# A change to a kernel

A Trainium2 kernel in raw Bass. Each change is traced through the code before it is run; then its result is given, and at the end why.

## The inputs

From the reference program:

~~~python
D_MODEL = 1024
BATCH = 1
SEQ = 512
DEPTH = 1
N_MIXERS = 3
NORM_EPS = 1e-6
RW_HEAD = 64
RW_HEADS = D_MODEL // RW_HEAD
RW_WIDTH = RW_HEADS * RW_HEAD
RW_DECAY_RANK = 64
RW_AAA_RANK = 64
RW_VRES_RANK = 32
RW_GN_EPS = 64e-5
SSD_EXPAND = 2
SSD_WIDTH = SSD_EXPAND * D_MODEL
SSD_HEAD = 64
SSD_HEADS = SSD_WIDTH // SSD_HEAD
SSD_GROUPS = 8
SSD_STATE = 128
SSD_CONV = 4
SSD_CHUNK = 128
SSD_CONV_DIM = SSD_WIDTH + 2 * SSD_GROUPS * SSD_STATE
SB_HEAD = 64
SB_HEADS = D_MODEL // SB_HEAD
SB_WIDTH = SB_HEADS * SB_HEAD
SB_BLOCK = 128
SB_SCALE = 1.0 / math.sqrt(SB_HEAD)
CTX_LEN = 256
GRID_W = 64
F_WIDTH = D_MODEL // 2
F_GROUPS = 4
F_GROUP_DIM = F_WIDTH // F_GROUPS
HEAD_DIM = 64
NA_WIDTH = D_MODEL - F_WIDTH
NA_HEADS = NA_WIDTH // HEAD_DIM
MIX_WIDTH = F_WIDTH + NA_WIDTH
IN_COLS = 2 * F_WIDTH + 4 * NA_WIDTH
WIN_ROWS_MAX = 8
WIN_COLS = 16
EPS = 1e-6
NEG_INF = -1e30
_drawn_inputs = setup_inputs
def setup_inputs(seed=0):
    out = dict(first_inputs(seed))
    for name, value in second_inputs(seed + 1).items():
        if name != "x":
            out[name + "_2"] = value
    return out
def setup_inputs(seed=0):
    import zlib
    import numpy as np
    out = dict(_drawn_inputs(seed))
    spreads = {}
    factors = {'l0_w_up': 5.234,
     'l0_k_k': 3.035,
     'l0_gn_b': 8.0,
     'norm_g_2': 7.303,
     'b_ada_2': 3.648,
     'q_norm_g_2': 8.0,
     'k_norm_g_2': 8.0,
     'rel_bias_2': 46.808}
    for name, (base, spread) in spreads.items():
        noise = np.random.default_rng([zlib.crc32(name.encode()), seed]).standard_normal(out[name].shape)
        drawn = base * np.exp(spread * noise) if base else spread * noise
        out[name] = __import__('jax').numpy.asarray(drawn.astype(out[name].dtype))
    for name, factor in factors.items():
        out[name] = (out[name] * factor).astype(out[name].dtype)
    return out
~~~

## The kernel

This version passes the check below. Parts that the changes do not touch are left out, as marked.

~~~python
import math
from contextlib import ExitStack
import numpy as np
import concourse.bass as bass
from concourse import mybir
T, D, P = 512, 1024, 128
KT, NT = D // P, T // P
PAIRS, HEADS, HD = 8, 16, 64
BLK = 16
LEVELS = 2
CH, NE = 64, T // 64
BATCHES, UNITS = 4, 16
# ... lines 13 to 16 left out
CTX, NAH, GW, GH = 256, 8, 64, 8
# ... lines 18 to 75 left out
def rwkv_then_grid_block(nc, x, vecs, consts, dft_t, near, w_in, w_up, a_up, w_out,
# ... lines 77 to 79 left out
    MUL, ADD, SUB, MAX = ALU.mult, ALU.add, ALU.subtract, ALU.max
    stack = ExitStack()
    with stack:
        def sem(name):
            return stack.enter_context(nc.semaphore(name))
# ... lines 85 to 115 left out
        ident, heads1, gram_mask = con("ident"), con("heads"), con("gram")
        sm = Room(0, SMALL_W)
        def small(w):
            at = sm.at
            sm.at += w
            assert sm.at <= SMALL_W
            return SMALL[:, at:at + w]
# ... lines 123 to 126 left out
        MID = small(16)
        GST = small(64 * 3)
        SILT = small(32)
        MODS = small(48).rearrange("p (c k) -> p c k", k=2)
        GSC = small(16).rearrange("p (c k) -> p c k", k=2)
        CST = small(8)
        MXN = small(32)
        SUMS = small(80)
        HVEC = small(2 * KT)
        NKA = small(KT)
        MXN2 = small(4)
        U256 = small(4)
        base = (fixed.at + 7) // 8 * 8
        roomA = Room(base, END)
        AR = roomA.take(8192).rearrange("p (s c t) -> p s c t", s=2, c=KT)
# ... lines 142 to 146 left out
        V = V_.rearrange("p (t n) -> p t n", t=NT)
# ... lines 148 to 150 left out
        HT = HT_.rearrange("p (c t) -> p c t", c=KT)
        b0 = roomA.at
        DX = roomA.take(4096).rearrange("p (c t) -> p c t", c=KT)
        XI = [roomA.take(4096).rearrange("p (c t) -> p c t", c=KT) for _ in range(2)]
        GT = XI[1]
        as_mix = lambda at: arena[:, at:at + 4096].rearrange("p (c t) -> p c t", c=KT)
        MIXES = [None, None, XI[1], as_mix(v_at), XI[0], DX]
        XHI, XLO = [{m: [rounded(f"{n}{m}_{c}", at + c * T, T) for c in range(KT)] for m, at in places}
# ... lines 159 to 164 left out
        UPS = roomA.take(1024)
        side = [slice(HD * i, HD * i + HD) for i in range(2)]
        SIGW, CSUM, E2, KMOD = [roomA.take(512) for _ in range(4)]
        SQ2 = [roomA.take(512) for _ in range(2)]
        root_b = roomA.take(520)
# ... lines 170 to 175 stand in the diff
        XST = arena[:, xi0:xi0 + 2048].rearrange("p (b s c e n) -> p b s c e n", b=2, s=2, c=4, e=NE)
        LTB = [a.rearrange("p (q a b) -> p q a b", q=2, a=BLK) for a in (ltb[:, 0:512], ltb[:, 512:1024])]
        XO = arena[:, xi0 + 2560:xi0 + 3584].rearrange("p (q s a b) -> p q s a b", q=2, s=2, a=BLK)
        XTMP = arena[:, xi0 + 3584:xi0 + 4096]
        SQ = arena[:, xi0 + 3072:xi0 + 4096]
# ... lines 181 to 194 left out
        YG = [y.rearrange("p (c t) -> p c t", c=KT) for y in YT]
# ... lines 196 to 205 left out
        XN = xn_flat.rearrange("p (t n) -> p t n", t=NT)
# ... lines 207 to 211 left out
        XR = arena[:, xr_at:xr_at + 4096].rearrange("p (t n) -> p t n", t=NT)
# ... lines 213 to 218 left out
        GATE = gate_flat.rearrange("p (c t) -> p c t", c=8)
        CX = gate_flat[:, 0:2048].rearrange("p (t n) -> p t n", t=2)
        CNT = gate_flat[:, 2048:4096].rearrange("p (c t) -> p c t", c=KT)
        CNJ = gate_flat[:, 2048:3072]
        X1 = arena[:, b0:b0 + 4096].rearrange("p (t n) -> p t n", t=NT)
        dhi = Room(b0 + 4096, END)
        VP = dhi.take(7 * 512).rearrange("p (t n) -> p t n", t=7)
# ... lines 226 to 234 left out
        BM = dhi.take(3 * NAH * WIN).rearrange("p (v h n) -> p v h n", v=3, h=NAH)
# ... lines 236 to 244 left out
        DTMP = [dhi.take(512) for _ in range(2)]
        DROOT = [GX[:, 0:512], dlo.take(512)]
        datt = Room(pr, END)
        PB = [datt.take(512) for _ in range(4)]
        PT = [datt.take(512) for _ in range(4)]
        RGATE = GX[:, 0:512].rearrange("p (c n) -> p c n", c=4)
        RSUM = GX[:, 512:1024]
        FIN = DROOT[1]
        bank_full = [sem(f"bank_full{b}") for b in range(8)]
        bank_free = [sem(f"bank_free{b}") for b in range(8)]
        weights_here = [sem(f"weights_here{s}") for s in range(3)]
        consts_rest = sem("consts_rest")
        consts_here, ups_here, x_again, ctx_here, rel_here, wx_here = [
            sem(n) for n in ("consts_here", "ups_here", "x_again", "ctx_here", "rel_here", "wx_here")]
        x_here = [sem(f"x_here{t}") for t in range(NT)]
# ... lines 260 to 265 stand in the diff
        csum_ready, decays_ready, a_ready, kmod_ready, rk_ready, kappa_ready, bonus_done = [
            sem(n) for n in ("csum_ready", "decays_ready", "a_ready", "kmod_ready", "rk_ready", "kappa_ready",
                             "bonus_done")]
        xn_rounded, xn_split, weights_split_d = sem("xn_rounded"), sem("xn_split"), sem("weights_split_d")
        mx_rounded, mx_split, mx_split_d, w2_rounded, w2_split = [
            sem(n) for n in ("mx_rounded", "mx_split", "mx_split_d", "w2_rounded", "w2_split")]
        weights_rounded, weights_split, mix_rough, mix_rounded = [
            sem(n) for n in ("weights_rounded", "weights_split", "mix_rough", "mix_rounded")]
        vectors_ready, gate_tanh, c_tanh = [sem(n) for n in ("vectors_ready", "gate_tanh", "c_tanh")]
        y_zeroed, ab_ready, inverted, expanded = [sem(n) for n in ("y_zeroed", "ab_ready", "inverted", "expanded")]
        inv_out = sem("inv_out")
        lt_back = [sem(f"lt_back{b}") for b in range(2)]
        lt_out = [sem(f"lt_out{i}") for i in range(2)]
        inv_back = [sem(f"inv_back{b}") for b in range(2)]
        mods_block, pv_done, sums_inverted = sem("mods_block"), sem("pv_done"), sem("sums_inverted")
        sums_spread = sem("sums_spread")
        mods_copied = sem("mods_copied")
        z_ready, y_ready, x_grown, x_added = [[sem(f"{n}{l}") for l in range(LEVELS)] for n in
                                              ("z_ready", "y_ready", "x_grown", "x_added")]
        rhs_ready, values_made, rhs_copied, sa_ready, sa_copied, v_beside, y_made, s_made, s_updated, y_copied = [
            sem(n) for n in ("rhs_ready", "values_made", "rhs_copied", "sa_ready", "sa_copied", "v_beside", "y_made", "s_made",
                             "s_updated", "y_copied")]
        centred, gn_squared, gn_sums, gn_root, y_normed, bv_ready, y_gated = [
            sem(n) for n in ("centred", "gn_squared", "gn_sums", "gn_root", "y_normed", "bv_ready", "y_gated")]
        n2_root, cn_root, cn_ready, xn_ready, mods_ready, pads_ready, gdiag_ready = [
            sem(n) for n in ("n2_root", "cn_root", "cn_ready", "xn_ready", "mods_ready", "pads_ready", "gdiag_ready")]
        qk_squared, qk_done = sem("qk_squared"), sem("qk_done")
        gate2_tanh, bm_ready, masked, out_ready, folded, sines_out = [
            sem(n) for n in ("gate2_tanh", "bm_ready", "masked", "out_ready", "folded", "sines_out")]
# ... lines 295 to 313 left out
        def block_view(n):
            _, k, w = stream[n]
            return WR[n % 3][:, 0:k * w].rearrange("p (k n) -> p k n", k=k)
        class Steps:
            def __init__(self, eng, s):
                self.eng, self.s, self.n = eng, s, 0
            def did(self, ins):
                ins.then_inc(self.s, 1)
# ... lines 322 to 324 left out
            def own(self, ins):
                self.did(ins)
                self.wait()
        where, uses = {}, [0] * 8
        block_key = {}
        def arrived(eng, key):
            b, n = where[key]
            eng.wait_ge(bank_full[b], n)
            return banks[b]
        def free(ins, key):
            ins.then_inc(bank_free[where[key][0]], 1)
        def stored(eng, key):
            b, n = where[key]
            eng.wait_ge(bank_free[b], n)
# ... lines 339 to 349 left out
        V_TILES = (1, 2, 3, 5, 6, 0)
# ... lines 351 to 365 left out
        def _(pe):
            mm = nc.tensor.matmul
# ... lines 368 to 373 left out
            def out_bank(key, b):
                if uses[b]:
                    pe.wait_ge(bank_free[b], uses[b])
                uses[b] += 1
                where[key] = (b, uses[b])
                return banks[b]
            turn = [0]
            def next_bank(key, n=6):
                turn[0] = (turn[0] + 1) % n
                return out_bank(key, turn[0])
            def full(ins, key):
                ins.then_inc(bank_full[where[key][0]], 1)
                block_key[taken[0] - 1] = key
# ... lines 387 to 394 left out
            def split_product(o, w_lo, w_hi, x_lo, x_hi, k):
                wk = slice(k * P, (k + 1) * P)
                mm(o[:, :], w_hi[:, wk], x_hi, start=(k == 0), stop=False)
                mm(o[:, :], w_hi[:, wk], x_lo, start=False, stop=False)
                return mm(o[:, :], w_lo[:, wk], x_hi, start=False, stop=(k == KT - 1))
            def accumulate(o, lhs, rhs, n=KT):
                for k in range(n):
                    last = mm(o, lhs(k), rhs(k), start=(k == 0), stop=(k == n - 1))
                return last
            pe.wait_ge(consts_here, 32)
            pe.wait_ge(x_scaled, NT)
            for c in range(KT):
                o = next_bank(("hT", c))
                for t in range(NT):
                    last = nc.tensor.transpose(o[:, t * P:(t + 1) * P], V[:, t, c * P:(c + 1) * P], ident)
                full(last, ("hT", c))
            w = weights()
            o = next_bank("low")
            pe.wait_ge(low_scaled, 2)
            for k in range(KT):
                pe.wait_ge(dx_ready, k + 1)
                for wk, x in ((w, HT[:, k, 1:T + 1]), (WMU, DX[:, k, :])):
                    for m in range(2):
                        last = mm(o[side[m], :], wk[:, k, 64 * m:64 * m + 64], x, start=(k == 0 and wk is w),
# ... lines 419 to 424 stand in the diff
                    o = next_bank((name, c))
                    for k in range(KT):
                        if c == 0:
                            pe.wait_ge(mixed, KT * (m - 2) + k + 1)
                        last = split_product(o, lo, hi, XLO[m][k][:, :], XHI[m][k][:, :], k)
                    full(last, (name, c))
# ... lines 431 to 438 stand in the diff
            bonus_bank = out_bank("bonus", 7)
            def bonus(c):
                pe.wait_ge(rk_ready, c + 1)
                for e in range(NE):
                    for h in range(2):
                        last = mm(bonus_bank[side[1 - h], e * KT + c:e * KT + c + 1], RKT[side[h], e * CH:(e + 1) * CH],
                                  vec("r_k", c)[side[h], :], start=True, stop=True, skip_group_check=True)
                if c < KT - 1:
                    last.then_inc(bonus_done, 1)
                else:
                    full(last, "bonus")
            def first_l(c):
                pe.wait_ge(ab_ready, c + 1)
                o = [next_bank(("lt", c, h)) for h in range(2)]
                for j in range(NT):
                    at = slice(j * P, (j + 1) * P)
                    for h in range(2):
                        last = mm(o[h][:, at], AB[side[h], c, at], AR[side[h], 0, c, at], start=True, stop=True,
                                  skip_group_check=True)
                        if j == NT - 1:
                            last.then_inc(bank_full[where["lt", c, h][0]], 1)
            for c in range(KT):
                o = [next_bank((name, c)) for name in ("w", "a")]
                for s, name in ((0, "w"), (1, "a")):
                    mm(o[s][:, :], UPS[side[s], c * P:(c + 1) * P], LOW[side[s], :], start=True, stop=True)\
                        .then_inc(bank_full[where[name, c][0]], 1)
# ... lines 465 to 468 left out
                o = next_bank(("v", b, h))
                for i in range(2):
                    t = 2 * h + i
                    last = accumulate(o[:, i * 256:(i + 1) * 256], lambda k: XI[0][:, k, t * P:(t + 1) * P],
                                      lambda k: w[:, k, :])
# ... lines 474 to 479 stand in the diff
            first_l(KT - 1)
            for c in range(KT):
                lo, hi = split_weights()
                o = next_bank(("g", c))
                for k in range(KT):
# ... lines 485 to 487 left out
                full(last, ("g", c))
            pe.wait_ge(kappa_ready, KT)
            def gram(g):
                e, hb = ORDER[g]
                at = slice(e * CH, (e + 1) * CH)
                o = [out_bank(("gram", g, h), 4 + h) for h in range(2)]
                for i in range(4):
                    c = 4 * hb + i
                    for s in range(2):
                        for h in range(2):
                            src = (AB, KB)[s]
                            last = mm(o[h][side[h ^ s], i * P:(i + 1) * P], src[side[h], c, at], AR[side[h], :, c, at],
                                      start=True, stop=True, skip_group_check=True)
                            if i == 3 and s == 1:
                                last.then_inc(bank_full[4 + h], 1)
            def turned(g):
                e, hb = ORDER[g]
                at = slice(e * CH, (e + 1) * CH)
                o = [out_bank(("turn", g, h), 4 + h) for h in range(2)]
                for i in range(4):
                    for s in range(2):
                        for h in range(2):
                            src = (AB, KB)[s]
                            last = mm(o[h][side[h ^ s], i * CH:(i + 1) * CH], src[side[h], 4 * hb + i, at],
                                      ident[side[h], side[h]], start=True, stop=True, skip_group_check=True)
                            if i == 3 and s == 1:
                                last.then_inc(bank_full[4 + h], 1)
            def off_product(g, l):
# ... lines 516 to 523 left out
                for i in range(4):
                    for h in range(2):
                        last = mm(z_out[l][side[h], i, :], GM[g % 4][side[h], h, i, 0:CH],
                                  halves(XS[side[h], g % 4, 0, i, :], BLK << l, 0), start=True, stop=True,
                                  skip_group_check=True)
# ... lines 529 to 532 left out
            def grow(g, l):
                pe.wait_ge(y_ready[l], g + 1)
                for i in range(4):
                    for h in range(2):
                        xt, y = XS[side[h], g % 4, 1, i, :], YL[side[h], l, i, :]
                        if l < LEVELS - 1:
                            mm(corners[l][0][side[h], i, :], xt, halves(y, BLK << l, 0), start=True, stop=True,
                               skip_group_check=True)
                        last = mm(corners[l][1][side[h], i, :], y, halves(xt, BLK << l, 1), start=True, stop=True,
                                  skip_group_check=True)
                last.then_inc(x_grown[l], 1)
            def rhs_values(g, i):
# ... lines 545 to 547 left out
                for h in range(2):
                    k = side[1 - h]
                    last = mm(rhs_out[side[h], i, :], GM[g % 4][k, h, i, 0:CH],
                              VC[k, e, (4 * hb + i) * HD:(4 * hb + i + 1) * HD], start=(i == 0), stop=(e == 0),
                              skip_group_check=True)
# ... lines 553 to 616 left out
            def turn_mods(n):
                pe.wait_ge(mods_copied, n + 1)
                for h in range(2):
                    at = 256 + 4 * n + 2 * h
                    last = mm(banks[MODS_BANK][:, at:at + 2], MROW[:, h * P:(h + 1) * P], con("pick"), start=True, stop=True,
                              skip_group_check=True)
                if n == 11:
                    last.then_inc(bank_full[MODS_BANK], 1)
            def turn_y(j, piece):
# ... lines 626 to 636 left out
                last.then_inc(bank_full[where[name, j, h][0]], 1)
# ... lines 638 to 684 left out
            def project_y(t, h):
# ... lines 686 to 693 left out
                last.then_inc(bank_full[where["o", t, h][0]], 1)
            def turn_x1(t):
                pe.wait_ge(xn_ready, t + 1)
                for h in range(2):
# ... lines 698 to 701 left out
                    last.then_inc(bank_full[where["xT", t, h][0]], 1)
# ... lines 703 to 710 left out
            for h in range(4):
# ... lines 712 to 717 left out
                last.then_inc(bank_full[where["cT", h][0]], 1)
            items = []
            def head_norm(i):
# ... lines 721 to 723 left out
                mm(o[:, 0:n], heads1, DTMP[i % 2][:, 0:n], start=True, stop=True)\
                    .then_inc(bank_full[where["ss", i][0]], 1)
# ... lines 726 to 797 left out
            def scores(p):
# ... lines 799 to 804 left out
                for i in range(2):
                    mm(o[i][:, 0:WIN], q[i], KTP[rows[i], c, qt * P:qt * P + WIN], start=True, stop=True,
                       skip_group_check=True)
                for i in range(2):
                    mm(o[i][:, WIN:WIN + CTX], q[i], CK[rows[i], c, :], start=True, stop=True, skip_group_check=True)\
                        .then_inc(bank_full[where["s", 2 * p + i][0]], 1)
            def turn_probs(n):
# ... lines 812 to 815 left out
                last.then_inc(bank_full[2 + n % 2], 1)
            def take_values(p):
# ... lines 818 to 826 left out
                for i in range(4):
                    t = qt + i if i < 2 else 3 + i
                    for h in range(2):
                        last = mm(o[HD * h:HD * h + HD, c * P:(c + 1) * P], VP[:, t, (2 * c + h) * HD:(2 * c + h + 1) * HD],
                                  PT[(2 * p + h) % 4][:, i * P:(i + 1) * P], start=(i == 0), stop=(i == 3),
                                  skip_group_check=True)
                last.then_inc(bank_full[b], 1) if c == NAH // 2 - 1 else last.then_inc(pv_done, 1)
            def turn_sums(qt):
# ... lines 835 to 838 left out
                last.then_inc(bank_full[2], 1)
# ... lines 840 to 853 left out
            for t in range(2):
                for i, (u, wave) in enumerate(((UE, cos128), (UO, sin128))):
# ... lines 856 to 858 left out
                    last.then_inc(bank_full[where["uc", i, t][0]], 1)
# ... lines 860 to 862 left out
            last.then_inc(bank_full[where["uc256"][0]], 1)
# ... lines 864 to 883 left out
            for h in range(2):
# ... lines 885 to 887 left out
                full_ins.then_inc(bank_full[where["gx", h][0]], 1)
# ... lines 889 to 909 left out
        def _(sp):
# ... lines 911 to 922 left out
            for n, (src, k, w) in enumerate(stream):
# ... lines 924 to 937 left out
                if n == 43:
# ... lines 939 to 941 left out
                    sp.wait_ge(y_gated, 2 * NT)
# ... lines 943 to 956 left out
        def _(act):
            A = nc.scalar.activation
# ... lines 959 to 973 left out
            A(rstd, ssq, ACT.Sqrt, bias=eps, scale=1.0 / D).then_inc(x_squared, 1)
            act.wait_ge(x_rooted, 1)
            for t in (2, 3):
                act.wait_ge(x_here[t], 16)
                A(V[:, t, :], V[:, t, :], ACT.Copy, scale=rstd[:, t:t + 1]).then_inc(x_scaled, 1)
            act.wait_ge(vectors_ready, 1)
            def copy_h(c):
                o = arrived(act, ("hT", c))
                free(A(HT[:, c, 1:T + 1], o[:, :], ACT.Copy, scale=vec("norm", c)), ("hT", c))
            def round_weights(i):
                n = (SPLIT_A + SPLIT_D)[i]
                act.wait_ge(weights_here[n % 3], 16 * (n // 3 + 1))
                A(WHI[n % 3][:, :], WR[n % 3][:, 0:1024], ACT.Copy).then_inc(weights_rounded, 1)
            def round_mix(m, c):
                act.wait_ge(mix_rough, KT * nth_split[m] + c + 1)
                A(XHI[m][c][:, :], MIXES[m][:, c, :], ACT.Copy).then_inc(mix_rounded, 1)
# ... lines 990 to 1000 left out
            free(A(LOW[side[1], :], o[side[1], :], ACT.Copy), "low")
            for c in range(KT):
                round_weights(c + 2)
                free(A(KB[:, c, :], arrived(act, ("k", c))[:, :], ACT.Copy), ("k", c))
                round_mix(3, c)
            def square_k(c):
                act.wait_ge(k_scaled, c + 1)
# ... lines 1008 to 1024 stand in the diff
                    o = arrived(act, ("lt", c, h))
                    if c:
                        act.wait_ge(lt_out[h], 16 * c)
                    free(A(LTS[h], o[:, :], ACT.Copy), ("lt", c, h))
                    stored(act, ("lt", c, h))
                    dst = bass.AP(lt_dram.tensor, at * NT * P * (P + 1), [[P, P], [P * (P + 1), NT], [1, P]])
                    act.dma_start(dst, LTS[h].rearrange("p (j t) -> p j t", j=NT)).then_inc(lt_out[h], 16)
# ... lines 1032 to 1040 left out
            for c in range(KT):
# ... lines 1042 to 1044 left out
                free(A(SIGW, o[:, :], ACT.Tanh, scale=0.5, bias=half_vec("w0", c)), ("w", c))
                free(A(AB[:, c, :], arrived(act, ("a", c))[:, :], ACT.Tanh, scale=0.5, bias=half_vec("a0", c)), ("a", c))
# ... lines 1047 to 1057 left out
                for s in range(2):
                    ins = A(vh.rearrange("p (i s) n -> p i s n", s=2)[:, :, s, :],
                            o[side[s], :].rearrange("p (i n) -> p i n", i=2), ACT.Copy)
                free(ins, ("v", b, h))
# ... lines 1062 to 1069 left out
            def take_gate(c):
# ... lines 1071 to 1073 left out
                A(SQ2[c % 2], o[:, :], ACT.Tanh, scale=0.5).then_inc(gate_tanh, 1)
# ... lines 1075 to 1083 left out
            A(CST[:, 0:1], CST[:, 4:5], ACT.Copy).then_inc(act_phase, 1)
# ... lines 1085 to 1091 left out
            def copy_rhs(g):
                act.wait_ge(rhs_ready, g + 1)
                A(RH, rhs_out, ACT.Copy).then_inc(rhs_copied, 1)
            def copy_sa(g):
                act.wait_ge(sa_ready, g + 1)
                for h in range(2):
                    A(SAV[side[h], g % 2, :, h, :], sa_out[side[h]], ACT.Copy).then_inc(sa_copied, 1)
            def copy_y(g):
# ... lines 1100 to 1102 left out
                A(YT[e // 2][:, at:at + 256].rearrange("p (c n) -> p c n", c=4), y_out, ACT.Copy).then_inc(y_copied, 1)
            def copy_mods(g, k):
                n = MODS_BY[g].get(k, 12)
                if n < 12:
                    act.wait_ge(mods_block, n + 1)
                    A(MROW, banks[MODS_BANK][:, 0:256], ACT.Copy).then_inc(mods_copied, 1)
            def take_y(j, h):
                o = arrived(act, ("yT", j, h))
                for i in range(4):
                    c = 4 * h + i
                    ins = A(YG[j][:, c, :], o[:, i * P:(i + 1) * P], ACT.Identity, bias=vec("gn_b", c),
                            scale=vec("gn_w", c))
                free(ins, ("yT", j, h))
            for g in range(-1, GROUPS + 5):
# ... lines 1117 to 1139 left out
                if g >= 7 and g % 4 == 3:
                    act.wait_ge(gn_sums, j + 1)
                    A(GST[:, 128 + 16 * j:144 + 16 * j], GST[:, 64 + 16 * j:80 + 16 * j], ACT.Sqrt, bias=gn_eps,
                      scale=1.0 / HD).then_inc(gn_root, 1)
# ... lines 1144 to 1148 left out
            A(SUMS[:, 2:4], SUMS[:, 0:2], ACT.Sqrt, bias=eps, scale=1.0 / D).then_inc(cn_root, 1)
            def square_x1(t):
# ... lines 1151 to 1153 left out
                A(rstd[:, t:t + 1], ssq[:, t:t + 1], ACT.Sqrt, bias=eps, scale=1.0 / D).then_inc(n2_root, 1)
            def take_x1(t):
                for h in range(2):
                    o = arrived(act, ("xT", t, h))
                    for i in range(4):
                        c = 4 * h + i
                        dst = XNP[:, c, HD:HD + T].rearrange("p (col r) -> p r col", r=GH)[:, 2 * t:2 * t + 2, :]
                        ins = A(dst, o[:, i * P:(i + 1) * P].rearrange("p (r col) -> p r col", r=2), ACT.Identity,
# ... lines 1162 to 1165 left out
            for h in range(4):
                o = arrived(act, ("cT", h))
                for i in range(2):
                    c = 2 * h + i
                    ins = A(CNT[:, c, :], o[:, i * 256:(i + 1) * 256], ACT.Identity, bias=MODS[:, c, 1:2],
# ... lines 1171 to 1185 left out
            def take_v(nb):
                at = slice(nb * 256, (nb + 1) * 256)
                for b3 in range(3):
                    o = arrived(act, ("vv", nb, b3)).rearrange("p (i n) -> p i n", i=2)
                    if b3 < 2:
                        t = V_TILES[2 * b3]
                        ins = A(VP[:, t:V_TILES[2 * b3 + 1] + 1:b3 + 1, at], o, ACT.Copy)
                    else:
                        A(VP[:, 6, at], o[:, 0, :], ACT.Copy)
                        for h, t in ((0, 4), (1, 0)):
                            ins = A(VP[side[h], t, at], o[side[h], 1, :], ACT.Copy)
                    free(ins, ("vv", nb, b3))
            def round_xn():
                stored(act, ("xT", 3, 1))
                for c in range(KT):
                    A(XNHI[c][:, :], XNP[:, c, HD:HD + T], ACT.Copy).then_inc(xn_rounded, 1)
# ... lines 1202 to 1242 left out
            def round_mx(c):
                A(MXHI[c][:, :], MIX[:, c, :], ACT.Copy).then_inc(mx_rounded, 1)
            def round_w2(i):
                n = len(stream) - 4 + i
                act.wait_ge(weights_here[n % 3], 16 * (n // 3 + 1))
                A(W2HI[i][:, :], WR[n % 3], ACT.Copy).then_inc(w2_rounded, 1)
# ... lines 1249 to 1252 left out
            for g in range(4):
                A(SINES[:, g, 1:T // 2], arrived(act, ("yf", g))[:, T // 2 + 1:T], ACT.Copy).then_inc(sines_out, 1)
# ... lines 1255 to 1267 left out
        def _(dve):
            TT, TS, STT = nc.vector.tensor_tensor, nc.vector.tensor_scalar, nc.vector.scalar_tensor_tensor
# ... lines 1270 to 1279 left out
            own.did(TS(HVEC, VECS[:, VEC["w0"]:VEC["w0"] + 2 * KT], 0.5, None, MUL))
            TS(NKA, VECS[:, VEC["k_a"]:VEC["k_a"] + KT], -1.0, 1.0, MUL, ADD).then_inc(vectors_ready, 1)
            dve.wait_ge(x_squared, 1)
            nc.vector.reciprocal(rstd, rstd).then_inc(x_rooted, 1)
            dve.wait_ge(x_rooted, 1)
            for t in (0, 1):
                dve.wait_ge(x_here[t], 16)
                TS(V[:, t, :], V[:, t, :], rstd[:, t:t + 1], None, MUL).then_inc(x_scaled, 1)
            def mix(m, c):
                ins = STT(MIXES[m][:, c, :], DX[:, c, :], vec("mu_" + "wakrvg"[m], c), HT[:, c, 1:T + 1], MUL, ADD)
                ins.then_inc(mix_rough if m in XHI else mixed, 1)
# ... lines 1291 to 1305 left out
            own.own(TS(SILT[:, 16:32], SILT[:, 0:16], 0.5, 0.5, MUL, ADD))
            own.did(TT(SILC[:, :, 0:2].rearrange("p c k -> p k c"), SILT[:, 16:32].rearrange("p (k c) -> p k c", k=2),
                       VECS[:, VEC["c"]:VEC["c"] + 16].rearrange("p (k c) -> p k c", k=2), MUL))
            for c in range(KT):
                mix(3, c)
            for c in range(KT):
                split_mix(3, c)
                stored(dve, ("k", c))
                TS(AR[:, 0, c, :], KB[:, c, :], vec("k_k", c), None, MUL).then_inc(k_scaled, 1)
# ... lines 1315 to 1327 stand in the diff
            PARTS = [(1, 5), (5, 8), (8, 11), (11, 13), (13, 15), (15, 16)]
            def solve(b, part):
                xo = XO[:, :, 0]
                if part == 0:
                    if b:
                        dve.wait_ge(inv_out, 16 * b)
                    own.own(nc.vector.memset(xo, 0.0))
                    own.did(nc.vector.memset(xo.rearrange("p q a b -> p q (a b)")[:, :, 0:BLK * BLK:BLK + 1], 1.0))
                    dve.wait_ge(lt_back[b], 32)
                    own.wait()
                for i in range(*PARTS[part]):
                    tmp = XTMP[:, 0:2 * i * i].rearrange("p (q k j) -> p q k j", q=2, k=i)
                    own.own(TT(tmp, xo[:, :, 0:i, 0:i].rearrange("p q j k -> p q k j"),
                               LTB[b][:, :, 0:i, i].unsqueeze(2).broadcast_to([P, 2, i, i]), MUL))
# ... lines 1342 to 1348 stand in the diff
                csum = CSUM.rearrange("p (e t) -> p e t", e=NE)
                own.own(nc.vector.tensor_tensor_scan(CSUM, con("reset"), SIGW, 0.0, MUL, ADD))
                if c:
                    dve.wait_ge(decays_ready, c)
                own.own(nc.vector.tensor_copy(MID[:, 0:NE], csum[:, :, CH // 2 - 1]))
                TT(csum, csum, MID[:, 0:NE].unsqueeze(2).broadcast_to([P, NE, CH]), SUB).then_inc(csum_ready, 1)
                stored(dve, ("a", c))
# ... lines 1356 to 1361 stand in the diff
                a8 = AR[:, 0, c, :].rearrange("p (e t) -> p e t", e=NE)
                own.did(STT(a8, a8, -1.0, E1[:, :, 0:CH], MUL, MUL))
                own.did(TT(F[:, c, 0:NE - 1], E1[:, 0:NE - 1, CH], MID[:, NE + 1:2 * NE], MUL))
# ... lines 1365 to 1370 stand in the diff
                for part in range(6):
                    solve(b, part)
                    if part in (1, 2, 4):
                        gate(3 * b + (1, 2, 4).index(part))
            def mask_gram(g, h):
                o = arrived(dve, ("gram", g, h)).rearrange("p (c n) -> p c n", c=4)
                free(TT(GM[g % 4][:, h], o, gram_mask.unsqueeze(1).broadcast_to([P, 4, 2 * CH]), MUL), ("gram", g, h))
# ... lines 1378 to 1381 left out
            free(nc.vector.tensor_copy(BON, arrived(dve, "bonus")[:, 0:64]), "bonus")
            nc.vector.tensor_copy(CST[:, 1:2], CST[:, 5:6]).then_inc(dve_phase, 1)
            others_done(dve, 1, dve_phase)
            def mask_z(g, l):
# ... lines 1386 to 1389 left out
                TT(halves2(YL[:, l], b, 0), z, m.unsqueeze(1).broadcast_to([P, 4, CH // 2 // b, b]), MUL)\
                    .then_inc(y_ready[l], 1)
            def add_x(g, l):
                dve.wait_ge(x_grown[l], g + 1)
                b = BLK << l
                for w in range(0 if l < LEVELS - 1 else 1, 2):
                    x = halves2(XS[:, g % 4, w], b, w)
                    ins = TT(x, x, corners[l][w].rearrange("p c (m b) -> p c m b", b=b), ADD)
                ins.then_inc(x_added[l], 1)
            def update(g):
# ... lines 1400 to 1404 left out
                f = F[:, 4 * hb:4 * hb + 4, e].unsqueeze(2).broadcast_to([P, 4, HD])
# ... lines 1406 to 1478 left out
            for t in range(2):
                TS(CX[:, t, :], CX[:, t, :], SUMS[:, 2 + t:3 + t], None, MUL).then_inc(cn_ready, 1)
            def norm_x1(t):
                dve.wait_ge(n2_root, t + 1)
                own.own(nc.vector.reciprocal(rstd[:, t:t + 1], rstd[:, t:t + 1]))
                TS(XN[:, t, :], X1[:, t, :], rstd[:, t:t + 1], None, MUL).then_inc(xn_ready, 1)
# ... lines 1485 to 1504 left out
            for i, key in enumerate(ITEMS):
                n = CTX if key[0] == "ck" else T
                if i == 4:
                    for c in range(KT):
                        dve.wait_ge(xn_rounded, c + 1)
                        TT(XNLO[c][:, :], XNP[:, c, HD:HD + T], XNHI[c][:, :].bitcast(f32), SUB).then_inc(xn_split, 1)
# ... lines 1511 to 1544 left out
            def mask_scores(n):
# ... lines 1546 to 1557 left out
                TS(MXN2[:, n % 4:n % 4 + 1], m2, -1.0, None, MUL).then_inc(masked, 1)
# ... lines 1559 to 1567 left out
            def invert_sums(qt):
# ... lines 1569 to 1571 left out
                nc.vector.reciprocal(s1, s1).then_inc(sums_inverted, 1)
            def gate_sums(qt):
# ... lines 1574 to 1576 left out
                ins = TT(RGATE, GATE[:, 4:8, qt * P:(qt + 1) * P], r, MUL)
                free(ins, ("rsum", qt))
            def gate_out(qt):
# ... lines 1580 to 1583 left out
                for i in range(4):
                    ins = STT(dst[:, i], o[:, i], 0.5, g[:, i], MUL, MUL)
# ... lines 1586 to 1614 left out
            for h in range(2):
                TT(GDIAG[h].rearrange("p (c n) -> p c n", c=4), ident.unsqueeze(1).broadcast_to([P, 4, P]),
                   MODS[:, 16 + 4 * h:20 + 4 * h, 0:1].broadcast_to([P, 4, P]), MUL).then_inc(gdiag_ready, 1)
# ... lines 1618 to 1620 left out
            for n in range(4):
                stored(dve, ("g2", n))
                o = arrived(dve, ("fo", n)).rearrange("p (r col) -> p r col", r=GH)
                free(STT(MIX[:, n, :].rearrange("p (r col) -> p r col", r=GH), o, 0.5,
# ... lines 1625 to 1628 left out
            for h in range(2):
                free(nc.vector.tensor_copy(GX[:, 512 * h:512 * h + 512], arrived(dve, ("gx", h))[:, :]), ("gx", h))
            for i in range(8):
# ... lines 1632 to 1638 left out
                free(TT(OUTB[i % 4], o, GX[:, nb * 256:(nb + 1) * 256].unsqueeze(1).broadcast_to([P, 2, 256]), MUL),
                     ("z", nb, th))
        @block.gpsimd
        def _(pool):
            TT, TS = nc.gpsimd.tensor_tensor, nc.gpsimd.tensor_scalar
# ... lines 1644 to 1651 left out
            for m in range(2):
                at = slice(64 * m, 64 * m + 64)
                mu = VECS[:, VEC["mu_" + "wa"[m]]:VEC["mu_" + "wa"[m]] + KT].unsqueeze(2).broadcast_to([P, KT, 64])
# ... lines 1655 to 1658 left out
            pool.wait_ge(consts_rest, 16)
            for c in range(KT):
                pool.wait_ge(a_ready, c + 1)
                TS(KMOD, AB[:, c, :], vec("k_a", c), NKA[:, c:c + 1], MUL, ADD).then_inc(kmod_ready, 1)
                pool.wait_ge(kmod_ready, c + 1)
# ... lines 1664 to 1671 stand in the diff
                TT(KB[:, c, :], KB[:, c, :], E2, MUL).then_inc(kappa_ready, 1)
                if c >= 6:
                    split_w(2 * KT + c - 6)
            for c in range(2, KT):
                split_w(2 * KT + c)
            pool.wait_ge(kappa_ready, KT)
            TT(CST[:, 3:4], CST[:, 6:7], CST[:, 6:7], ADD).then_inc(pool_phase, 1)
            blocks = con("blocks").rearrange("p (m n) -> p m n", n=BLK).unsqueeze(1)
            def expand(g):
# ... lines 1681 to 1686 left out
                TT(XS[:, g % 4].rearrange("p s c (m n) -> p (s c) m n", n=BLK),
                   x.unsqueeze(2).broadcast_to([P, 8, CH // BLK, BLK]),
                   blocks.broadcast_to([P, 8, CH // BLK, BLK]), MUL).then_inc(expanded, 1)
# ... lines 1690 to 1701 left out
            def bonus_v(j):
                pool.wait_ge(y_made, DONE_BY[j])
                v = V[:, j, :].rearrange("p (h n) -> p h n", n=HD)
                TT(v, v, BON[:, 16 * j:16 * j + 16].unsqueeze(2).broadcast_to([P, HEADS, HD]), MUL).then_inc(bv_ready, 1)
# ... lines 1706 to 1724 left out
            nc.gpsimd.memset(KTP[:, :, HD + T:PADT], 0.0).then_inc(pads_ready, 1)
            pool.wait_ge(rel_here, 16 * 17)
            near_v = NEAR.rearrange("p (v a b) -> p v a b", v=3, b=GH)
            for v in range(3):
                for h in range(NAH):
                    r = REL[:, h * RBW:h * RBW + 1]
                    bias = bass.AP(r.tensor, r.offset + 7 * 31, [list(r.ap[0]), [1, 32], [-31, GH]])
                    ins = TT(BM[:, v, h, :].rearrange("p (a b) -> p a b", b=GH), bias, near_v[:, v], ADD)
                    if (v, h) != (2, NAH - 1):
                        own.did(ins)
            ins.then_inc(bm_ready, 1)
# ... lines 1736 to 1798 left out
~~~

## The check

Each version is built for the chip and then run in the instruction-level simulator with its race detector on. The run must end, and the outputs must be finite and agree with the reference within bounds. A version can fail by a data race, a semaphore race, a deadlock, NaN or inf, wrong values, a read of memory that it has not written, or a refusal by the build. The simulator fills memory that was never written with NaN and refuses most reads of bytes that still belong to an earlier tile. The race detector takes semaphore waits and drains, with what follows from them, as order. Queue order serves between TensorE's matmuls and transposes, except in the row-tile case below; on another engine it does not order a compute instruction's write after an earlier compute instruction's read, whatever the distance. It also counts as data races, when nothing orders them, two engines on one PSUM bank and 32-partition quadrant, reads included; two matmuls from different row tiles of one tiling mode into one bank and quadrant; and two Pool instructions in which different Q7 cores both read or both write the same 16 partitions, the cores being counted from each operand's start partition. A wait on an engine's compute instruction covers its earlier compute instructions. Most reads of SBUF or PSUM bytes last written under another tensor's name are refused, padding included.

## Change 1, to the kernel above

~~~diff
--- before.py
+++ after.py
@@ -170,6 +170,8 @@
         ROOT = [roomA.take(512), root_b[:, 0:512]]
         E1 = root_b.rearrange("p (e t) -> p e t", e=NE)
         RKT = ROOT[0]
+        KNORM = [ROOT[c % 2] for c in range(KT - 1)] + [SQ2[0]]
+        KINV = [small(2 * NT) for _ in range(2)]
         xi0 = b0 + 4096
         LTS = [roomA.take(512) for _ in range(2)]
         ltb = roomA.take(1024)
@@ -260,6 +262,7 @@
         out_stored = [sem(f"out_stored{i}") for i in range(4)]
         act_steps, dve_steps, pool_steps = sem("act_steps"), sem("dve_steps"), sem("pool_steps")
         act_phase, dve_phase, pool_phase = sem("act_phase"), sem("dve_phase"), sem("pool_phase")
+        k_inverse, k_spread = sem("k_inverse"), sem("k_spread")
         x_summed, x_rooted, dx_ready, low_scaled = [sem(n) for n in ("x_summed", "x_rooted", "dx_ready", "low_scaled")]
         x_squared, x_scaled, mixed = sem("x_squared"), sem("x_scaled"), sem("mixed")
         k_scaled, k_squared, kk_done = sem("k_scaled"), sem("k_squared"), sem("kk_done")
@@ -419,6 +422,12 @@
                                   stop=(k == KT - 1 and wk is WMU), skip_group_check=True)
             full(last, "low")
             pe.wait_ge(consts_rest, 16)
+            def turn_norm(c):
+                pe.wait_ge(k_spread, c + 1)
+                o = next_bank(("kn", c))
+                for t in range(NT):
+                    last = nc.tensor.transpose(o[:, t * P:(t + 1) * P], KNORM[c][:, t * P:(t + 1) * P], ident)
+                full(last, ("kn", c))
             for m, name in ((2, "k"), (3, "r")):
                 for c in range(KT):
                     lo, hi = split_weights()
@@ -431,8 +440,12 @@
                     if m == 3:
                         pe.wait_ge(k_squared, c + 1)
                         o = next_bank(("kss", c))
-                        ins = mm(o[:, :], heads1, SQ2[c % 2], start=True, stop=True)
-                        ins.then_inc(bank_full[where["kss", c][0]], 1)
+                        for t in range(NT):
+                            last = mm(o[:, 2 * t:2 * t + 2], SQ2[c % 2][:, t * P:(t + 1) * P], heads1[:, 0:P:HD], start=True,
+                                      stop=True, skip_group_check=True)
+                        last.then_inc(bank_full[where["kss", c][0]], 1)
+                        if c:
+                            turn_norm(c - 1)
             stored(pe, "low")
             pe.wait_ge(ups_here, 32)
             pe.wait_ge(vectors_ready, 1)
@@ -474,6 +487,8 @@
                     if c and i == 0:
                         bonus(c - 1)
                 full(last, ("v", b, h))
+                if c == 0:
+                    turn_norm(KT - 1)
                 if c >= 1:
                     first_l(c - 1)
             bonus(KT - 1)
@@ -1008,17 +1023,23 @@
                 if c >= 2:
                     arrived(act, ("kss", c - 2))
                 A(SQ2[c % 2], AR[:, 0, c, :], ACT.Square).then_inc(k_squared, 1)
+            def spread_norm(c):
+                act.wait_ge(k_inverse, c + 1)
+                if c >= 2:
+                    arrived(act, ("kn", c - 2))
+                A(KNORM[c].rearrange("p (t n) -> p t n", n=HD), KINV[c % 2].unsqueeze(2).broadcast_to([P, 2 * NT, HD]), ACT.Copy)\
+                    .then_inc(k_spread, 1)
             square_k(0)
             for c in range(KT):
                 if c + 1 < KT:
                     square_k(c + 1)
                 if c + 10 < 2 * KT:
                     round_weights(c + 10)
+                if c:
+                    spread_norm(c - 1)
                 free(A(AR[:, 1, c, :], arrived(act, ("r", c))[:, :], ACT.Copy), ("r", c))
-                o = arrived(act, ("kss", c))
-                if c >= 2:
-                    act.wait_ge(kk_done, c - 1)
-                free(A(ROOT[c % 2], o[:, :], ACT.Sqrt), ("kss", c))
+                free(A(KINV[c % 2], arrived(act, ("kss", c))[:, 0:2 * NT], ACT.Sqrt), ("kss", c))
+            spread_norm(KT - 1)
             def copy_l(c):
                 for h in range(2):
                     k, at = 2 * c + h, 4 * (c // 2) + 2 * h + c % 2
@@ -1315,13 +1336,15 @@
             arrived(dve, ("k", 7))
             for c in range(KT):
                 mix(4, c)
+            def norm_k(c):
+                free(TT(AR[:, 0, c, :], AR[:, 0, c, :], arrived(dve, ("kn", c))[:, :], MUL).then_inc(kk_done, 1), ("kn", c))
             for c in range(KT):
                 stored(dve, ("kss", c))
-                own.own(TS(ROOT[c % 2], ROOT[c % 2], 1e-12, None, MAX))
-                own.own(nc.vector.reciprocal(ROOT[c % 2], ROOT[c % 2]))
-                TT(AR[:, 0, c, :], AR[:, 0, c, :], ROOT[c % 2], MUL).then_inc(kk_done, 1)
-            for c in range(KT):
+                own.own(TS(KINV[c % 2], KINV[c % 2], 1e-12, None, MAX))
+                nc.vector.reciprocal(KINV[c % 2], KINV[c % 2]).then_inc(k_inverse, 1)
                 mix(5, c)
+                if c:
+                    norm_k(c - 1)
             def gate(cc):
                 dve.wait_ge(gate_tanh, cc + 1)
                 free(STT(GT[:, cc, :], SQ2[cc % 2], 1.0, arrived(dve, ("g", cc))[:, :], ADD, MUL), ("g", cc))
@@ -1342,7 +1365,6 @@
                     own.own(nc.vector.tensor_reduce(xo[:, :, i, 0:i], tmp, AX.X, ADD))
                 if part == 5:
                     nc.vector.tensor_copy(XO[:, :, 1], xo.rearrange("p q a b -> p q b a")).then_inc(inverted, 1)
-            dve.wait_ge(kk_done, KT)
             for c in range(KT):
                 stored(dve, ("w", c))
                 own.own(TS(SIGW, SIGW, 0.5, 0.5, MUL, ADD))
@@ -1356,6 +1378,7 @@
                 TS(AB[:, c, :], AB[:, c, :], 0.5, 0.5, MUL, ADD).then_inc(a_ready, 1)
                 dve.wait_ge(a_ready, c + 1)
                 dve.wait_ge(kmod_ready, c + 1)
+                dve.wait_ge(kk_done, KT - 1 if c < KT - 1 else KT)
                 own.own(TT(AB[:, c, :], AB[:, c, :], AR[:, 0, c, :], MUL))
                 dve.wait_ge(decays_ready, c + 1)
                 own.did(TT(AB[:, c, :], AB[:, c, :], E2, MUL))
@@ -1365,6 +1388,8 @@
                 dve.wait_ge(rk_ready, c + 1)
                 r8 = AR[:, 1, c, :].rearrange("p (e t) -> p e t", e=NE)
                 TT(r8, r8, E1[:, :, 1:CH + 1], MUL).then_inc(ab_ready, 1)
+                if c == 0:
+                    norm_k(KT - 1)
                 split_mix(5, c)
             arrived(dve, ("v", 3, 1))
             for b in range(2):
@@ -1664,8 +1689,7 @@
                 stored(pool, ("k", c))
                 own.own(TT(KB[:, c, :], KB[:, c, :], KMOD, MUL))
                 stored(pool, ("r", c))
-                if c:
-                    pool.wait_ge(bonus_done, c)
+                arrived(pool, ("kn", KT - 2)) if c == 0 else pool.wait_ge(bonus_done, c)
                 TT(RKT, KB[:, c, :], AR[:, 1, c, :], MUL).then_inc(rk_ready, 1)
                 pool.wait_ge(decays_ready, c + 1)
                 pool.wait_ge(rk_ready, c + 1)
~~~

### Trace

1. The hunks, in order.
 - Buffers: `KNORM` takes `ROOT[0]`/`ROOT[1]` alternately for c 0..6 and `SQ2[0]` for c 7. `KINV` is two [128, 8] pieces of SMALL.
 - Semaphores `k_inverse` and `k_spread` are new.
 - PE: `turn_norm(c)` makes four transposes into a bank keyed ("kn", c). "kss" becomes four N=2 matmuls, tokens on partitions. `turn_norm(KT - 1)` runs after the first v block.
 - ACT: `spread_norm` broadcasts `KINV` into `KNORM`. Sqrt now writes `KINV`.
 - DVE: max and reciprocal act on 8 columns, `mix(5, c)` moves into that loop, and `norm_k` multiplies from PSUM. The `kk_done` wait moves into the decay loop, and `norm_k(7)` goes to the end of its trip 0.
 - Pool: at c 0 it waits for ("kn", 6) before writing `RKT`.

2. Is the arithmetic the same? For block t, lhsT is `SQ2[:, 128t:128t+128]` and rhs is `heads1[:, 0:P:HD]`, columns 0 and 64. Out is [128 tokens, 2 heads] at columns 2t and 2t+1, so t = 3 fills 6..7 and `0:2 * NT` reads exactly 0..7. `KNORM` viewed as (8, 64) puts entry 2t+h at columns 128t+64h onward. The transpose of block t therefore gives [channel, token] with channel half h holding 1/norm of head h. `AR` is [channel, token], so shapes and meaning agree. The max with 1e-12 still follows the sqrt.

3. Operand legality. The transposes put fp32 [128, 128] into 512-column banks, as `hT` does with the same `ident`. The four kss matmuls share a bank with start=True; the Trainium skill's PSUM page says the flag clears bits, not data, and nothing accumulates here, so earlier columns survive. `norm_k` reads one PSUM input and one SBUF input, which VectorE permits. ACT reads a stride-0 SBUF view. Pool waits only on a semaphore and touches no PSUM.

4. Does SMALL hold 16 more columns? The printed pieces sum to 456 columns; lines 123 to 126 and `SMALL_W` are left out, so the total cannot be formed. Growth is 64 bytes per partition.

5. `KINV` reuse. ACT's Sqrt for c writes `KINV[c % 2]`, which ACT's `spread_norm(c - 2)` read. ACT queue order does not count here. Take c = 2: Sqrt waits `arrived(act, ("kss", 2))`. PE emits kss(2) after `turn_norm(0)` of trip 1, which waits k_spread >= 1, set by `spread_norm(0)`. The read is complete. For c = 7, kss(7) follows `turn_norm(5)` and k_spread >= 6, the completion of `spread_norm(5)`. DVE's accesses finish before k_inverse, on which that spread waited.

6. `KNORM` reuse. `spread_norm(c)` for c >= 2 waits for kn(c-2), the last reader of the same ROOT. For c = 7 the target is `SQ2[0]`, last written by `square_k(6)` and read by kss(6). PE trip 6 issues kss(6) before kn(5), and `arrived(act, ("kn", 5))` covers it, since PE transposes and matmuls complete in order. Later `take_gate(0)` overwrites `SQ2[0]` after g(0) arrives, which PE issues after kn(7).

7. Does `RKT` (ROOT[0]) or `E1` (over ROOT[1]) overwrite a live `KNORM`? KNORM[6] is ROOT[0]; Pool waits for kn(6), its reader, before the first RKT write. KNORM[5] is ROOT[1]. DVE's last `norm_k` in the norm loop is `norm_k(6)`, waiting for kn(6), which PE issues after kn(5); csum_ready for c 0 comes after it. The ACT lines that write E1 are left out; the printed `csum_ready` before `decays_ready` is the ordering they carried over the old ROOT too.

8. `AR[:, 0, c]` in place. `norm_k(c)` waits kn(c), hence k_spread c+1, hence ACT's completed `square_k(c)`, which itself waited k_scaled. Both the earlier DVE write and the ACT read are ordered. In the decay loop, c 0..6 wait kk_done >= 7, covering norms 0..6; c 7 waits 8. norm_k(7) is issued in trip 0, so trip 7 can meet its wait. All kk_done increments come from DVE in one order.

9. Deadlock in the r phase? PE trip 1: r(1), kss(1) with k_squared 2 (ACT trip 0), then kn(0) with k_spread 1. ACT trip 1 runs `spread_norm(0)` on k_inverse 1, set by DVE trip 0 from kss(0), freed by ACT trip 0. DVE trip 1 needs kss(1) freed, later in ACT trip 1, whose r(1) and kss(1) precede kn(0) on PE. ACT trip 2's wait for k_inverse 2 needs DVE trip 1's reciprocal, before `norm_k(0)`. In the last trip kn(6) needs k_spread 7 from ACT trip 7, supplied by DVE trip 6. No cycle.

10. Deadlock over banks? Rotation is six. In trip c, kn(c-1) takes the bank of kn(c-3), freed by DVE `norm_k(c-3)` in trip c-2. Around kn(7) the run is r7, kss7, kn6, w0, a0, v0, kn7, so kn7 reuses r7's bank, freed by ACT. Then w1 takes kss7's, a1 kn6's, v1 w0's, lt(0) those of a0 and v0, and w2 takes kn7's, freed at the end of DVE trip 0. That trip needs k_inverse 8, spread 7, w0, a0, decays and rk_ready, none later on PE than kn7. Left-out ACT lines could hold another kk_done wait; none is printed.

11. `mix(5, c)` writes DX in place earlier than before. All of `mix(4)` precedes it, and `arrived(dve, ("k", 7))` comes after PE's `low` reads of DX. mix_rough increments keep the order m 2, 3, 5. `round_mix(5, ...)` call sites are left out, unchanged in ACT order.

12. Two increments on one instruction? `norm_k` is `free(TT(...).then_inc(kk_done, 1), ("kn", c))`. It relies on then_inc returning the instruction and on two semaphores being accepted. Printed older code gives one per instruction (`if c < KT - 1: ... else: full(...)`). The Trainium skill does not say how many are allowed. Nothing printed refutes it, so it stays a residual build risk.

13. Weighing: values, reuse, bank rotation and waits all close. The riskiest new access is Pool's RKT write over KNORM[6], closed by `arrived(pool, ("kn", KT - 2))`. The remaining doubts are the double increment and the unseen SMALL width, both build matters. The forecast is a pass.

Verdict before the run: it passes the check (chance of passing: 77 in 100).

### Result

The version was refused by the build.

~~~text
AssertionError: I-7278: 2 semaphore updates (kk_done, bank_free4) on one instruction; bass accepts 1. The compiler would reject bank_free4. Put bank_free4 on a later instruction.
  line 1288, in rwkv_then_grid_block: @block.vector
  line 1347, in _: norm_k(c - 1)
  line 1340, in norm_k: free(TT(AR[:, 0, c, :], AR[:, 0, c, :], arrived(dve, ("kn", c))[:, :], MUL).then_inc(kk_done, 1), ("kn", c))
  line 338, in free: ins.then_inc(bank_free[where[key][0]], 1)
~~~

## Trying a fix

Step 12 names this doubt: `norm_k` chains `kk_done` and then `free`, whose `bank_free4` is the second update that I-7278 refuses. Since ("kn", c) is freed by that same multiply, its bank count can also serve the decay loop, so `kk_done` can go.

~~~diff
--- before.py
+++ after.py
@@ -1338,5 +1338,5 @@
                 mix(4, c)
             def norm_k(c):
-                free(TT(AR[:, 0, c, :], AR[:, 0, c, :], arrived(dve, ("kn", c))[:, :], MUL).then_inc(kk_done, 1), ("kn", c))
+                free(TT(AR[:, 0, c, :], AR[:, 0, c, :], arrived(dve, ("kn", c))[:, :], MUL), ("kn", c))
             for c in range(KT):
                 stored(dve, ("kss", c))
@@ -1379,5 +1379,5 @@
                 dve.wait_ge(a_ready, c + 1)
                 dve.wait_ge(kmod_ready, c + 1)
-                dve.wait_ge(kk_done, KT - 1 if c < KT - 1 else KT)
+                stored(dve, ("kn", c))
                 own.own(TT(AB[:, c, :], AB[:, c, :], AR[:, 0, c, :], MUL))
                 dve.wait_ge(decays_ready, c + 1)
~~~

Each `norm_k` now carries one update. `stored(dve, ("kn", c))` waits for exactly the multiply that wrote `AR[:, 0, c, :]`; PE reuses the bank only after that free, so a later increment cannot stand in for it. `norm_k(7)` still precedes trip 7. A left-out wait on `kk_done` would now deadlock, though every printed one is replaced. Faults of the simulated run, hidden so far by the refusal, weigh more. Chance of passing: 73 in 100.

The patched version deadlocked.

~~~text
DeadlockException: Deadlock detected!
simulate(): machine quiescent with 7 timeline(s) still parked — deadlock:
  Core 0: ACT waits for DVE, DVE waits for PE, PE waits for ACT.
  Core 0: ACT is stuck at I-6510 (EventSemaphore, just before kernel.py:1112): dve_phase (Sem138) is 0 and must be >= 1. DVE I-7678 (TensorCopy, kernel.py:1408) would add 1, but comes 7 instructions after I-7667, where DVE is stuck.
  Core 0: DVE is stuck at I-7667 (TensorTensor, kernel.py:1402): bank_full4 (Sem104) is 15 and must be >= 16. PE I-1416 (Matmult, kernel.py:514) would add 1, but comes 15 instructions after I-1401, where PE is stuck; 46 more instructions would add to it.
[cut]
~~~

### A second try, on top of the first

The run shows the build refusal cured; a deadlock it hid now shows. DVE, at I-7667 in `mask_gram`, needs `bank_full4` 16. PE's I-1416 (line 514) is the fifteenth matmul of the first gram, so I-1401 precedes its first: the wait for bank 5. PE's own line is cut. Rotation explains it: 81 `next_bank` calls used to precede `gram`, leaving g(2) and g(3) in banks 4 and 5. The eight ("kn", c) make 89, leaving g(6) and g(7) there. The printed solve loop gates only 0 to 5, so gates 6 and 7 likely follow `mask_gram` in left-out lines. The repair here is to restore 81. Shifting `turn` later would tie g(0) to lt(7), so each kn takes its own kss bank instead.

~~~diff
--- before.py
+++ after.py
@@ -425,5 +425,5 @@
             def turn_norm(c):
                 pe.wait_ge(k_spread, c + 1)
-                o = next_bank(("kn", c))
+                o = out_bank(("kn", c), where["kss", c][0])
                 for t in range(NT):
                     last = nc.tensor.transpose(o[:, t * P:(t + 1) * P], KNORM[c][:, t * P:(t + 1) * P], ident)
~~~

The old rotation returns, with g(6) and g(7) in banks 2 and 3. Each kn(c) waits for ACT's Sqrt to free kss(c), then holds that bank. kss(c + 3) comes after `norm_k(c)`. kn(6) is freed before w(1); kn(7), in bank 3, must be freed before v(1), and DVE's trip 0 needs nothing later from PE. Races past the point of the deadlock, unseen so far, remain the main risk. Chance of passing: 80 in 100.

The patched version passed the check.

The run confirms both edits together, without a chip. The patch cures both faults: one update per multiply, and the old rotation. It gives up nothing of the change. That DVE gates 6 and 7 follow `mask_gram` was a guess at left-out lines; "PE waits for ACT" does not name DVE. The total of 81 counts the printed calls only. That I-1401 is the wait for bank 5 was not shown either: PE's line is cut, and `gram` asks for bank 4 first, so with neither g(6) nor g(7) freed PE would stop at bank 4. "kss(c + 3) comes after `norm_k(c)`" holds only to c = 4; a(0) takes the bank of kn(5).

## Why change 1 failed

An instruction accepts one semaphore update, by the message. A helper's update counts too: the body of `free` is itself a `then_inc`. Before the change the multiply read `ROOT[c % 2]` in SBUF and released no bank, so `kk_done` was its only update. Reading the norms from PSUM added the second.

The second fault has another rule: `next_bank` hands out banks by a running count, so calls added early move every later tenant. `gram` and `turned` name banks 4 and 5 outright. Before the change the printed calls left there g(2) and g(3), which the solve loop gates; eight more calls put g(6) and g(7) there, which that loop does not gate. With the old rotation back, the version passed. Which left-out line frees those two banks, and what it waits for, the runs do not show.

On a chip. The build refuses this version, so no program exists and nothing reaches a chip.

The trace in hindsight. Step 12 quoted the expression in short and saw that it relies on two semaphores being accepted on one instruction, then closed with "Nothing printed refutes it, so it stays a residual build risk". That made the absence of a printed rule a reason to pass, and step 13 kept the forecast there. Step 3, on legality, counted PSUM inputs but not semaphore updates.

The printed code leaned the other way. `full(last, "bonus")` is the alternative to `last.then_inc(bonus_done, 1)`, and `take_values` chooses between `bank_full[b]` and `pv_done` on its last matmul. Neither raises both, and a wait on `stored` could have carried the same order.

Step 10 is where the second fault slipped by. Its recount of the reuse around kn(7) holds, but it stopped at w(2). It did not follow the rotation to `gram`, which takes banks 4 and 5 whatever the turn is, so step 13's claim that bank rotation closes was too wide. The patched version leaves the rotation as it was before the change. The SMALL total was never a cause of either failure.

To carry over. When an operand moves from SBUF to a PSUM bank, the instruction that releases the bank gains an update; count the `then_inc` calls on it through helpers such as `free`, because by the message an instruction accepts only one. Also follow a bank rotation that gains calls down to the first code that names its banks outright.
